# A change to a kernel

A Trainium2 kernel in raw Bass. Each change is traced through the code before it is run; then its result is given, and at the end why.

## The inputs

From the reference program:

~~~python
D_MODEL = 1024
BATCH = 1
SEQ = 256
DEPTH = 4
MEM_LEN = 256
N_MIXERS = 3
MIX_W = 3 * D_MODEL // 4
XATTN_HEADS = 4
XATTN_W = D_MODEL - MIX_W
XATTN_HD = XATTN_W // XATTN_HEADS
DA_HD = 64
DA_HEADS = MIX_W // (2 * DA_HD)
Q_BLOCK = 128
N_BUCKETS = 32
MAX_DISTANCE = 128
HG_DK = 128
HG_HEADS = MIX_W // HG_DK
HG_DV = MIX_W // HG_HEADS
HG_CHUNK = 64
CONV_W = 3
D_FF = ((8 * D_MODEL // 3 + 255) // 256) * 256
LN_EPS = 1e-5
ALPHA = (2 * DEPTH) ** 0.25
BETA = (8 * DEPTH) ** -0.25
N_ATTN = (DEPTH + 2) // 3
N_HGRN = (DEPTH + 1) // 3
N_CONV = DEPTH // 3
ATTN_IN = 3 * MIX_W + XATTN_W
HGRN_IN = 5 * MIX_W + XATTN_W
CONV_IN = 3 * MIX_W + XATTN_W
kernel_name = 'hybrid_diffattn_hgrn2_shortconv_encoder'
_drawn_inputs = setup_inputs
def setup_inputs(seed: int = 0) -> dict:
    key = jax.random.key(seed)
    ks = jax.random.split(key, 18)
    def nrm(k, shape, scale):
        return jax.random.normal(k, shape, jnp.float32) * scale
    return {
        'x': nrm(ks[0], (BATCH, SEQ, D_MODEL), 1.0),
        'mem': nrm(ks[1], (BATCH, MEM_LEN, D_MODEL), 1.0),
        'rel_bias': nrm(ks[2], (N_BUCKETS, DA_HEADS), 0.5),
        'attn_w_in': nrm(ks[3], (N_ATTN, D_MODEL, ATTN_IN), D_MODEL ** -0.5),
        'attn_lambda': nrm(ks[4], (N_ATTN, 4, DA_HD), 0.1),
        'attn_subln': 1.0 + nrm(ks[5], (N_ATTN, 2 * DA_HD), 0.02),
        'hgrn_w_in': nrm(ks[6], (N_HGRN, D_MODEL, HGRN_IN), D_MODEL ** -0.5),
        'hgrn_lower_bound': 1.0 + nrm(ks[7], (DEPTH, 2, MIX_W), 0.1),
        'hgrn_norm': 1.0 + nrm(ks[8], (N_HGRN, MIX_W), 0.02),
        'conv_w_in': nrm(ks[9], (N_CONV, D_MODEL, CONV_IN), D_MODEL ** -0.5),
        'conv_w': nrm(ks[10], (N_CONV, CONV_W, MIX_W), CONV_W ** -0.5),
        'mem_w_kv': nrm(ks[11], (DEPTH, D_MODEL, 2 * XATTN_W), D_MODEL ** -0.5),
        'w_o': nrm(ks[12], (DEPTH, D_MODEL, D_MODEL), BETA * D_MODEL ** -0.5),
        'ln_gain': 1.0 + nrm(ks[13], (DEPTH, 2, D_MODEL), 0.02),
        'ln_bias': nrm(ks[14], (DEPTH, 2, D_MODEL), 0.02),
        'ffn_w_up': nrm(ks[15], (DEPTH, D_MODEL, 2 * D_FF), D_MODEL ** -0.5),
        'ffn_conv': nrm(ks[16], (DEPTH, CONV_W, 2 * D_FF), CONV_W ** -0.5),
        'ffn_w_down': nrm(ks[17], (DEPTH, D_FF, D_MODEL), BETA * D_FF ** -0.5),
    }
def setup_inputs(seed=0):
    import zlib
    import numpy as np
    out = dict(_drawn_inputs(seed))
    spreads = {}
    factors = {'attn_subln': 8.0, 'hgrn_lower_bound': 8.0, 'hgrn_norm': 25.421}
    for name, (base, spread) in spreads.items():
        noise = np.random.default_rng([zlib.crc32(name.encode()), seed]).standard_normal(out[name].shape)
        drawn = base * np.exp(spread * noise) if base else spread * noise
        out[name] = __import__('jax').numpy.asarray(drawn.astype(out[name].dtype))
    for name, factor in factors.items():
        out[name] = (out[name] * factor).astype(out[name].dtype)
    return out
~~~

## The kernel

This version passes the check below. Parts that the changes do not touch are left out, as marked.

~~~python
import math
from contextlib import ExitStack
import numpy as np
import concourse.bass as bass
from concourse import mybir
P = 128
SEQ = 256
D = 1024
KT = D // P
TT = SEQ // P
DEPTH = 4
MIX = 768
HEADS = MIX // P
PAIRS = HEADS // 2
XH = 4
XHD = 64
XW = XH * XHD
HD = 64
NB = 32
MAXD = 128
DFF = 2816
GROUPS = DFF // (2 * P)
UPT = 2 * DFF // P
EPS = 1e-5
ALPHA = (2 * DEPTH) ** 0.25
UNIT = 8 * P
WARM_UP = 2
WARM_X = (2, 2)
WARM_NORM = 6
RAW, SPLIT, AHEAD = 5, 5, 4
LEVELS = 8
ALU = mybir.AluOpType
ACT = mybir.ActivationFunctionType
F32 = mybir.dt.float32
F32R = mybir.dt.float32r
U8 = mybir.dt.uint8
AX = mybir.AxisListType.X
def layer_kind(layer):
    return ("attn", "hgrn", "conv")[layer % 3]
def make_schedule():
    chunks, items = [], []
    rounded = set()
    def round_early(u):
        rounded.add(u)
        items.append(("hi", u))
    def split_units(u):
        items.extend([("lo", u)] if u in rounded else [("hi", u), ("lo", u)])
    late = []
    LATER = {"UA": "taps", "UB": "taps"}
    def chunk(form, role, layer, index, between=(), after=(), held=False):
        c = len(chunks)
        chunks.append((form, role, layer, index))
        levels = role in ("FF", "FB", "HQ", "HV", "HG")
        split_units(2 * c + AHEAD)
        items.append(("half", c, 0))
        if levels:
            round_early(2 * c + 1 + AHEAD)
        items.extend(between)
        items.extend(late)
        late.clear()
        if role in LATER:
            late.append((LATER[role], c))
        if not held and c:
            split_units(2 * c + 1 + AHEAD)
        items.append(("half", c, 1))
        if levels:
            round_early(2 * c + 2 + AHEAD)
        items.extend(after)
    items.append(("turn", "x", 0))
    items.append(("turn", "x", 1))
    for u in range(AHEAD):
        split_units(u)
    norms = 0
    for layer in range(DEPTH):
        kind = layer_kind(layer)
        it = lambda name, *a: (name, layer, *a)
        chunk("F", "XQ", layer, 0)
        if layer == 0:
            items.append(("turn", "mem", 0))
            split_units(1 + AHEAD)
        if kind == "attn":
            order = [("F", "QK", h) for h in range(HEADS)] + [("T", "V", 0), ("T2", "V", 1), ("T2", "V", 2)]
            at = {0: [it("xlog", 0), it("xlog", 1)], 1: [it("xexp", 0)], 2: [it("xexp", 1), it("xprob", 0)],
                  3: [it("xprob", 1)], 5: [it("log", 0), it("log", 1)],
                  6: [it("exp", 0), it("xturn", 0)], 7: [it("exp", 1), it("xpv", 0)],
                  8: [it("prob", 0), it("xturn", 1)], 9: [it("prob", 1), it("xpv", 1), it("log", 2), it("log", 3), it("turnw", 0)],
                  10: [it("exp", 2)], 11: [it("turnw", 1), it("exp", 3), it("prob", 2)],
                  12: [it("prob", 3)], 13: [it("turnw", 2), it("log", 4), it("log", 5), it("pv", 0), it("pv", 1)],
                  14: [it("ms", 0), it("exp", 4)], 15: [it("turnw", 3), it("tok", 0), it("exp", 5), it("prob", 4)],
                  16: [it("scale", 0), it("prob", 5)], 18: [it("turnw", 4), it("pv", 2), it("pv", 3), it("turnw", 5)],
                  19: [it("pv", 4), it("pv", 5), it("ms", 1), it("tok", 1), it("ms", 2)], 20: [it("scale", 1), it("tok", 2)],
                  21: [it("scale", 2)]}
            at[14].append(("seed", 2 * layer, 0))
            at[16].append(("seed", 2 * layer, 1))
            if layer == 0:
                order[1:1] = [("F", "KM", 0), ("T", "VM", 0)]
                at = {h + 4: row for h, row in at.items()}
                at[0], at[1] = [("turn", "mem", 1)], [("bias_rows",)]
                at[5].append(("prepare",))
        elif kind == "conv":
            order = [("F", "CG", 0), ("F", "CG", 1), ("F", "CB", 0), ("F", "CG", 2), ("F", "CG", 3), ("F", "CB", 1),
                     ("F", "CG", 4), ("F", "CG", 5), ("F", "CB", 2)]
            at = {0: [it("xlog", 0), it("xexp", 0), it("xlog", 1), it("xexp", 1)], 1: [it("xprob", 0), it("xprob", 1)],
                  4: [it("xturn", 0)], 5: [it("xpv", 0)], 8: [it("xturn", 1)], 9: [it("xpv", 1)]}
            at.update({15: [("seed", 2 * layer, 1)], 16: [("seed", 2 * layer, 0)]})
        else:
            order = []
            for p in range(PAIRS):
                order += [("F", "FF", p), ("F", "FB", p), ("F", "HQ", p)]
            order += [("T", "HV", 0), ("T2", "HV", 1), ("T2", "HV", 2)]
            order += [("F", "HG", p) for p in range(PAIRS)]
            at = {0: [it("xlog", 0), it("xexp", 0), it("xlog", 1), it("xexp", 1)], 1: [it("xprob", 0), it("xprob", 1)],
                  4: [it("xturn", 0)], 5: [it("xpv", 0)], 6: [it("xturn", 1)], 7: [it("xpv", 1)]}
            at[26], at[28] = [("seed", 2 * layer, 0)], [("seed", 2 * layer, 1)]
            for p, first in enumerate((7, 14, 21)):
                for n in range(LEVELS + 1):
                    at.setdefault(first + n, []).append(it("level", p, n))
                    if n + 1 < LEVELS:
                        at[first + n].append(it("keys", p, n + 1))
            for p in range(PAIRS):
                c = len(chunks) + 3 * p
                at.setdefault(6 * p + 2, []).append(("gates", c))
                at.setdefault(6 * p + 4, []).append(("gates", c + 1))
                at.setdefault(6 * p + 5, []).append(it("sums", p))
                at.setdefault(6 * p + 6, []).extend([("q0", c + 2), it("queries", p, 0)])
                at.setdefault(6 * p + 7, []).insert(len(at[6 * p + 7]) if p else 0, it("queries", p, 1))
                at.setdefault(2 * (4 * PAIRS + p) + 2, []).append(("outgate", len(chunks) + 4 * PAIRS + p))
            for h, more in {20: [it("hpv", 0)], 22: [it("ms", 0)], 23: [it("tok", 0)], 24: [it("hpv", 1)],
                            25: [it("ms", 1)], 27: [it("tok", 1)], 29: [it("scale", 0)], 30: [it("hpv", 2)],
                            31: [it("ms", 2), it("scale", 1)], 32: [it("tok", 2)], 33: [it("scale", 2)]}.items():
                at.setdefault(h, []).extend(more)
        order += [("O", "WO", (n, pair)) for n, pair in enumerate((3, 0, 1))]
# ... lines 133 to 135 left out
        def close(form, role, index, following):
# ... lines 137 to 139 left out
            last = m == 2 * DEPTH - 1
            items.extend([("half", c, 0), ("stats", m, 0), ("hi", 2 * c - 1 + AHEAD), ("half", c, 1)])
            items.extend([("norm", m, 0), ("lo", 2 * c - 1 + AHEAD), ("hi", 2 * c + AHEAD)])
            items.append(("stats", m, 1))
            items.extend([("norm", m, 1), ("turn", m, 0)] if following else [("norm", m, 1)] if last else
                         [("turn", m, 0), ("norm", m, 1)])
            if following:
                chunks.append(following)
                items.extend([("half", c + 1, 0), ("hi", 2 * c + 1 + AHEAD), ("turn", m, 1, 0), ("lo", 2 * c + AHEAD),
                              ("part", c + 1)])
            elif not last:
                items.extend([("warm",), ("early", c + 1, 0), ("turn", m, 1, 0), ("early", c + 1, 1)])
            if not following:
                items.append(("hi", 2 * c + 1 + AHEAD))
            if not last:
                items.append(("turn", m, 1, 1))
            if following:
                items.append(("half", c + 1, 1))
            else:
                items.append(("lo", 2 * c + AHEAD))
            items.append(("lo", 2 * c + 1 + AHEAD))
            if following:
                split_units(2 * c + 2 + AHEAD)
                split_units(2 * c + 3 + AHEAD)
            norms += 1
        more = layer + 1 < DEPTH
# ... lines 166 to 174 left out
    units = 2 * len(chunks)
    return chunks, [i for i in items if i[0] not in ("hi", "lo") or i[1] < units]
def trunk_kernel(nc, stream, x, mem, rel_bias, ln, lam, subln, lower, hnorm, cconv, fconv,
                 ident_c, onehot_c, masks_c, out):
# ... lines 179 to 187 left out
    for c, (form, role, layer, index) in enumerate(chunks):
# ... lines 189 to 192 left out
    for c, (form, role, layer, index) in enumerate(chunks):
# ... lines 194 to 197 left out
    for pos, item in enumerate(items):
# ... lines 199 to 201 left out
    conv_wide = set(conv_chunks[2:8])
    qk_wide = {c for c, ch in enumerate(chunks) if ch[1] == "QK" and ch[3] < 3 and (ch[2] or ch[3])}
    qk_low = {c: n + 1 for n, c in enumerate(sorted(qk_wide))}
    xq_wide = {c for c, ch in enumerate(chunks) if ch[1] == "XQ" and ch[2]}
    conv_low = {c: n for n, c in enumerate(c for c in conv_chunks if chunks[c][1] == "CG" or c in conv_wide)}
    logit_ord = {pos: n for n, pos in enumerate(p for p, i in enumerate(items) if i[0] in ("xlog", "log"))}
    logit_name = [i[0] for i in items if i[0] in ("xlog", "log")]
    head_logit = [n for n, name in enumerate(logit_name) if name == "log"]
    exp_ord = {pos: n for n, pos in enumerate(p for p, i in enumerate(items) if i[0] in ("xexp", "exp"))}
    logits_of = {item[1]: logit_ord[pos] + 1 for pos, item in enumerate(items) if pos in logit_ord}
    prob_ord = {pos: n for n, pos in enumerate(p for p, i in enumerate(items) if i[0] in ("xturn", "turnw"))}
    prob_pos = {n: pos for pos, n in prob_ord.items()}
    prob_ord.update({pos: n for n, pos in enumerate(p for p, i in enumerate(items) if i[0] in ("xprob", "prob"))})
    xprob_ord = [prob_ord[p] for p, i in enumerate(items) if i[0] == "xprob"]
    EARLY_TURNS = {(m, 1) for m in range(2 * DEPTH - 1)}
    turn_ord = {}
    for item in items:
        if item[0] == "turn":
            turn_ord.setdefault(item[1:3], len(turn_ord))
    early = {item[1] for item in items if item[0] == "early"}
    pair_ord, pv_pos = {}, {}
    side_ord, side_users = {}, ([], [])
    norm_chunk = {}
    last_chunk = None
    for pos, item in enumerate(items):
        name, banks = item[0], ()
        if name == "half":
            last_chunk = item[1]
        elif name == "stats" and item[2] == 0:
            norm_chunk[item[1]] = last_chunk
        if name == "turn" and item[1:3] in EARLY_TURNS:
            banks = ()
        elif name in ("turn", "xturn"):
            banks = (0, 1)
        elif (name == "early" and item[2] == 0 or name == "half" and item[2] == 0 and item[1] not in early) and (
                chunks[item[1]][1] in ("UA", "UB") or item[1] in xq_wide | qk_wide):
            banks = (proj_ord[item[1]] % 2,)
        elif name in ("turnw", "bias_rows"):
            banks = (0,)
        elif name == "scale" and layer_kind(item[1]) == "attn":
            banks = (item[2] % 2,)
        elif name == "pv" and item[2] == 4:
            banks = (0,)
        elif name == "hpv" and item[2] + 1 < PAIRS:
            banks = (1 - level_bank,)
        elif name == "hpv" or name == "scale" and layer_kind(item[1]) == "hgrn":
            banks = (0 if item[2] + 1 == PAIRS else 1,)
        elif name in ("xpv", "scale", "hpv") or (name == "pv" and item[2] % 2 == 0):
            banks = (1,)
        elif name == "level":
            banks = (item[3] % 2,)
            level_bank = item[3] % 2
        if name == "hpv" or (name == "pv" and item[2] % 2 == 0):
            p = item[2] if name == "hpv" else item[2] // 2
            pair_ord[item[1], p] = len(pair_ord)
            pv_pos[item[1], p] = pos
# ... lines 258 to 261 left out
    with ExitStack() as ctx:
        def sb(name, shape, dt=F32):
            return ctx.enter_context(nc.sbuf_tensor(name, shape, dt))
        def sem(name):
            return ctx.enter_context(nc.semaphore(name))
        PAIR = [ctx.enter_context(nc.psum_tensor(f"pair{b}", [P, 2, 512], F32)) for b in range(2)]
        PROJ, SIDE = [t[:, 0, :] for t in PAIR], [t[:, 1, :] for t in PAIR]
        ACC_PAIR = [ctx.enter_context(nc.psum_tensor(f"acc{b}", [P, 2, 512], F32)) for b in range(2)]
        ACC = [t[:, i, :] for t in ACC_PAIR for i in range(2)]
# ... lines 271 to 273 left out
        xT = sb("xT", [P, KT, 2, SEQ], F32R)
        xT_hi, xT_lo = xT[:, :, 0, :], xT[:, :, 1, :]
        memT_hi = sb("memT_hi", [P, KT, SEQ], F32R)
        memT_lo = sb("memT_lo", [P, KT, SEQ], F32R)
        mixT_hi = sb("mixT_hi", [P, KT, SEQ], F32R)
        mixT_lo = sb("mixT_lo", [P, KT, SEQ], F32R)
        x_tok = sb("x_tok", [P, TT, D])
        gains = sb("gains", [P, 2, D])
        xq = sb("xq", [P, 2, SEQ])
        km = sb("km", [P, 2, SEQ])
        vm = sb("vm", [P, 2, XW])
        v_tok = sb("v_tok", [P, TT, MIX])
        ex = sb("ex", [P, 2, 2, 2, SEQ])
        mixed = sb("mixed", [P, 512])
        with ExitStack() as place:
            def here(name, shape, dt=F32):
                return place.enter_context(nc.sbuf_tensor(name, shape, dt))
            prob = here("prob", [P, 2, 2, 2, SEQ])
            xprobT = here("xprobT", [P, 2, 2, SEQ])
        with ExitStack() as place:
            gate = here("gate", [P, PAIRS, 512])
            OD = here("od", [P, PAIRS, 2, 2, P])
        kept = sb("kept", [P, 12 * 256])
        with ExitStack() as place:
            y_tok = here("y_tok", [P, TT, D])
            gT_hi = here("gT_hi", [P, 2, 2, SEQ], F32R)
            gT_lo = here("gT_lo", [P, 2, 2, SEQ], F32R)
            hid = here("hid", [P, 2, 2, SEQ])
            cv = here("cv", [P, 2, 2, SEQ])
            sil = here("sil", [P, 2, SEQ])
            gated = here("gated", [P, 2, SEQ])
            bias = here("bias", [P, HEADS, 384])
            onehot = here("onehot", [NB, 512])
            table = here("table", [NB, HEADS])
            bias_rows = here("bias_rows", [HEADS, 512])
            masks_in = here("masks_in", [P, LEVELS, P])
            lam_w = here("lam_w", [P, 2, 4, HD])
            lam_prod = here("lam_prod", [P, 2, 2, HD])
        with ExitStack() as place:
            here("beside_y", [P, TT, D])
            qk = here("qk", [P, 2, 2, SEQ])
            lg = here("lg", [P, 2, 2, 2, SEQ])
            a_out = here("a_out", [P, PAIRS, 512])
            here("beside_bias", [P, 512 + HEADS * 384])
            probT = here("probT", [P, HEADS, 2, SEQ])
            a_sq = here("a_sq", [P, PAIRS, 512])
        qd = sb("qd", [P, 2, HEADS, SEQ])
        ke = sb("ke", [P, 2, HEADS, SEQ])
        tot = sb("tot", [P, 2, HEADS * SEQ])
        QD, KE, TOT = [[t[:, d] for d in range(2)] for t in (qd, ke, tot)]
        q0 = sb("q0", [P, HEADS, SEQ])
        ksum = sb("ksum", [P, HEADS, SEQ])
        DG = sb("dg", [P, PAIRS, 2, 2, P])
        with ExitStack() as place:
            zeros = here("zeros", [P, 512])
        sig = sb("sig", [P, 2, 512])
        ident = sb("ident", [P, P])
# ... lines 331 to 349 left out
        row_max = sb("row_max", [P, 2, 4])
        neg_max = sb("neg_max", [P, 2, 4])
        row_sum = sb("row_sum", [P, 2, 4])
        row_inv = sb("row_inv", [P, 2, 4])
        ms_sum = sb("ms_sum", [P, PAIRS, 4])
        ms_eps = sb("ms_eps", [P, PAIRS, 4])
        ms_r = sb("ms_r", [P, PAIRS, 4])
        def level_keys(p):
            return ex[:].rearrange("p a b c s -> p (a b c s)")[:, p * 512:(p + 1) * 512]
        def crossed(of, lower, start, count, b):
            other = HEADS * SEQ
            return bass.AP(tensor=of, offset=lower * other + start,
                           ap=[[2 * other, P], [2 * b, count // (2 * b)], [b + (1 - 2 * lower) * other, 2], [1, b]])
        def block_parts(of, p, b, upper, count):
            other = HEADS * SEQ
            return bass.AP(tensor=of, offset=2 * p * SEQ + upper * b,
                           ap=[[2 * other, P], [other + (1 - 2 * upper) * b, 2], [2 * b, SEQ // b],
                               [1 if count else 0, b]])
        def head_out(layer, p):
            return QD[0][:, 2 * p:2 * p + 2, :].rearrange("p h s -> p (h s)") if layer == 1 else a_out[:, p, :]
        def head_sq(layer, p):
            return QD[1][:, 2 * p:2 * p + 2, :].rearrange("p h s -> p (h s)") if layer == 1 else a_sq[:, p, :]
        raw_landed = [sem(f"raw_landed{i}") for i in range(RAW)]
        hi_ready, lo_ready, unit_done = sem("hi_ready"), sem("lo_ready"), sem("unit_done")
        first_hi, first_lo = sem("first_hi"), sem("first_lo")
        acc_done, seeded = sem("acc_done"), sem("seeded")
        x_landed = [sem("x_landed0"), sem("x_landed1a"), sem("x_landed1b")]
        mem_landed, ident_landed = sem("mem_landed"), sem("ident_landed")
        table_landed, small_landed, bias_landed, rows_out = sem("table_landed"), sem("small_landed"), sem("bias_landed"), sem("rows_out")
        gains_landed, out_landed = sem("gains_landed"), sem("out_landed")
        consts_ready = sem("consts_ready")
        turned, turn_hi, turn_lo = sem("turned"), sem("turn_hi"), sem("turn_lo")
        rows_done, rows_ready = sem("rows_done"), sem("rows_ready")
        xq_lower, qk_lower = sem("xq_lower"), sem("qk_lower")
        xq_ready, km_ready, vm_ready = sem("xq_ready"), sem("km_ready"), sem("vm_ready")
        qk_ready, v_ready, value_done = sem("qk_ready"), sem("v_ready"), sem("value_done")
        logits_done, max_ready, exp_ready, prob_ready = sem("logits_done"), sem("max_ready"), sem("exp_ready"), sem("prob_ready")
        xprob_ready = sem("xprob_ready")
        prob_turned, probT_ready = sem("prob_turned"), sem("probT_ready")
        xprob_turned, xprobT_ready = sem("xprob_turned"), sem("xprobT_ready")
        pv_done, xpv_done, sq_ready = sem("pv_done"), sem("xpv_done"), sem("sq_ready")
        ms_eps_ready, ms_r_ready, tok_ready = sem("ms_eps_ready"), sem("ms_r_ready"), sem("tok_ready")
        scale_done, scale_hi, scale_read, mix_ready, xmix_ready = sem("scale_done"), sem("scale_hi"), sem("scale_read"), sem("mix_ready"), sem("xmix_ready")
        lower_out, hid_ready, cv_ready, conv_ready, silu_ready, g_ready = sem("lower_out"), sem("hid_ready"), sem("cv_ready"), sem("conv_ready"), sem("silu_ready"), sem("g_ready")
        var_ready, rstd_ready, x_ready = sem("var_ready"), sem("rstd_ready"), sem("x_ready")
        sig_ready, sig_used, off_ready = sem("sig_ready"), sem("sig_used"), sem("off_ready")
# ... lines 396 to 402 left out
        scratch = nc.dram_tensor("bias_scratch", [HEADS, 512], F32, kind="Internal").ap()
        out_dram = out.rearrange("b (t p) d -> p (b t) d", p=P)
        x_dram = x.rearrange("b (t p) d -> p (b t) d", p=P)
        mem_dram = mem.rearrange("b (t p) d -> p (b t) d", p=P)
        small = [(onehot, onehot_c), (table, rel_bias), (masks_in, masks_c), (fconv_w, fconv),
                 (cconv_w, cconv), (hnorm_w, hnorm), (subln_w, subln), (lower_w, lower)]
        SMALL = 16 * (len(small) - 2 + 1)
        def first_of(layer, roles):
            return next(c for c, ch in enumerate(chunks) if ch[2] == layer and ch[1] in roles)
        load_gains = {}
        for layer in range(DEPTH):
            load_gains[first_of(layer, ("XQ",)) + 8] = 2 * layer
            load_gains[first_of(layer, ("UA",)) + 8] = 2 * layer + 1
        def act_of(form, role, layer, index):
            if role in ("KM", "VM"):
                return [lambda k, s: memT_hi[:, k, s], lambda k, s: memT_lo[:, k, s]]
            if role == "WO":
                return [lambda k, s: mixT_hi[:, 2 * index[1] + k, s], lambda k, s: mixT_lo[:, 2 * index[1] + k, s]]
            if role == "DN":
                g = index[1] % 2
                return [lambda k, s: gT_hi[:, g, k, s], lambda k, s: gT_lo[:, g, k, s]]
            return [lambda k, s: xT_hi[:, k, s], lambda k, s: xT_lo[:, k, s]]
        def norms_before(layer, role):
            return 2 * layer + (1 if role in ("UA", "UB") else 0)
        def proj_read(n):
            c = proj_chunk[n]
            form, role, layer, index = chunks[c]
            u = role_ord[c]
            return {"XQ": lambda: (xq_ready, u + 1), "KM": lambda: (km_ready, u + 1), "VM": lambda: (vm_ready, u + 1),
                    "QK": lambda: (qk_ready, u + 1), "V": lambda: (v_ready, value_ord[layer, index] + 1),
                    "HV": lambda: (v_ready, value_ord[layer, index] + 1),
                    "UA": lambda: (hid_ready, 2 * u + 1), "UB": lambda: (hid_ready, 2 * u + 2),
                    "FF": lambda: (sig_ready, sig_ord[c] + 1), "FB": lambda: (sig_ready, sig_ord[c] + 1),
                    "HQ": lambda: (sig_used, sig_ord[c] + 1), "HG": lambda: (sig_used, sig_ord[c] + 1),
                    "CG": lambda: (prod_ready, u + 1), "CB": lambda: (gb_read, u + 1)}[role]()
        def values_of(layer, p):
            return value_ord[layer, 0 if p == 0 else 2] + 1
        def logits_read(n):
            return (exp_ready if logit_name[n] == "xlog" else max_ready), n + 1
        def side_read(b, n):
# ... lines 443 to 447 left out
            if name in ("half", "early"):
                return proj_read(proj_ord[item[1]])
            if name == "xturn":
                return xprobT_ready, 2 * u + k + 1
            if name == "scale":
                return (mix_ready, PAIRS * item[1] + item[2] + 1) if layer_kind(item[1]) == "attn" else (scale_read, item[2] + 1)
            if name == "level":
                return (off_ready, item[2] + 1) if item[3] == LEVELS else (level_read[item[2]], item[3] + 1)
            if name in ("pv", "hpv"):
                return sq_ready, pair_ord[item[1], item[2] if name == "hpv" else item[2] // 2] + 1
            return {"bias_rows": rows_ready, "turnw": probT_ready, "xpv": xmix_ready}[name], u + 1
        def scale_hi_count(layer, p):
            return sum(1 for i in items if i[0] == "scale" and layer_kind(i[1]) == "attn" and i[1:] <= (layer, p))
        def x_count(m, t, h):
            return 2 * (TT * m + t) + h + 1
        def side_bank(pos, k=0):
            return SIDE[side_ord[pos, k][0]]
        def turn_bank(pos, b):
            return ACC[b] if items[pos][1:3] in EARLY_TURNS else side_bank(pos, b)
        def turn_parts(item):
            return range(2) if len(item) == 3 else item[3:]
        block = ctx.enter_context(nc.Block())
        @block.sync
        def _(sp):
            sp.dma_start(x_tok[:, 0], x_dram[:, 0]).then_inc(x_landed[0], 16)
            sp.dma_start(ident[:], ident_c).then_inc(ident_landed, 16)
            for h in range(2):
                at = slice(h * 512, (h + 1) * 512)
                sp.dma_start(x_tok[:, 1, at], x_dram[:, 1, at]).then_inc(x_landed[1 + h], 16)
            def load_unit(u):
                sp.dma_start(raw[:, u % RAW, :], stream[u // 2, :, (u % 2) * UNIT:(u % 2 + 1) * UNIT]).then_inc(
                    raw_landed[u % RAW], 16)
            for u in range(4):
                load_unit(u)
            for dst, src in small[:2]:
                sp.dma_start(dst[:], src).then_inc(table_landed, 16)
            load_unit(4)
            sp.dma_start(y_tok[:], mem_dram).then_inc(mem_landed, 16)
            def load_small(n):
                if n < len(small):
                    dst, src = small[n]
                    sp.dma_start(dst[:], src).then_inc(small_landed, 16)
                elif n == len(small):
                    sp.dma_start(lam_w[:], bass.AP(tensor=lam.tensor, offset=0, ap=[[0, P], [1, 2 * 4 * HD]])).then_inc(
                        small_landed, 16)
            def load_bias():
                sp.dma_start(bias[:], bass.AP(tensor=scratch.tensor, offset=1,
                                              ap=[[1, P], [512, HEADS], [1, 384]])).then_inc(bias_landed, 16)
            for u in range(RAW, 2 * nchunks):
                c = u // 2
                sp.wait_ge(lo_ready, u - RAW + 1)
                load_unit(u)
                load_small(2 + u - RAW)
                if u % 2 == 0 and c in load_gains:
                    m = load_gains[c]
                    if m >= 1:
                        sp.wait_ge(x_ready, x_count(m - 1, 1, 1))
                    sp.dma_start(gains[:], bass.AP(tensor=ln.tensor, offset=m * 2 * D,
                                                   ap=[[0, P], [1, 2 * D]])).then_inc(gains_landed, 16)
                if u == RAW + 6:
                    sp.wait_ge(rows_ready, 1)
                    sp.dma_start(scratch, bias_rows[:]).then_inc(rows_out, 16)
                if u == RAW + 8:
                    sp.wait_ge(rows_out, 16)
                    load_bias()
                if u == 2 * first_of(2, ("CG",)) + 16:
                    sp.wait_ge(x_ready, x_count(3, 1, 1))
                    load_bias()
            for t in range(TT):
                for h in range(2):
                    at = slice(h * 512, (h + 1) * 512)
                    sp.wait_ge(x_ready, x_count(2 * DEPTH - 1, t, h))
                    sp.dma_start(out_dram[:, t, at], x_tok[:, t, at]).then_inc(out_landed, 16)
            sp.wait_ge(out_landed, 16 * 2 * TT)
        @block.tensor
        def _(pe):
            def side(pos, k=0):
                b, n = side_ord[pos, k]
                if n:
                    pe.wait_ge(*side_read(b, n - 1))
                return SIDE[b]
            def logits_banks(pos):
                n = logit_ord[pos]
                if n >= 2:
                    pe.wait_ge(*logits_read(n - 2))
                return ACC[2 * (n % 2)], ACC[2 * (n % 2) + 1]
            def half(c, i, pos, begun=False):
# ... lines 535 to 541 left out
                else:
                    pe.wait_ge(lo_ready, 2 * c + (2 if final or c in early else i + 1))
                slot = (2 * c + i) % SPLIT
                if i == 0:
# ... lines 546 to 557 left out
                    else:
                        n = norms_before(layer, role)
                        xT_turned = 4 if n == 0 else 8 + 4 * n
                        if not begun and c not in early:
                            pe.wait_ge(turn_lo, xT_turned - 1 if form == "F" else xT_turned)
                    if form != "O" and (begun or c not in early):
                        n = proj_ord[c]
                        if n >= 2:
                            pe.wait_ge(*proj_read(n - 2))
                if role in ("UA", "UB") and (begun or c in early):
                    t = 0 if begun else 1
                    tok = slice(t * P, (t + 1) * P)
                    for ii, first in [(i, 0), (i, KT // 2)] if begun else [(0, 0), (1, 0), (0, KT // 2), (1, KT // 2)] if i == 0 else []:
# ... lines 571 to 573 left out
                        for k in range(first, first + KT // 2, 2):
# ... lines 575 to 577 left out
                            for kk in (k, k + 1):
                                last = pe.matmul(bank[:, tok], w_lo[:, slot, kk * P:(kk + 1) * P], xT[:, kk, 0, tok],
                                                 start=False, stop=(kk == KT - 1), skip_group_check=True)
                    if not begun:
                        if i == 0:
                            last.then_inc(unit_done, 2)
# ... lines 584 to 656 left out
                else:
                    def add(c, ks, t, h):
                        b_hi, b_lo = act_of(*chunks[c])
                        n, tok, dst, at = chunks[c][3][0], slice(t * P, (t + 1) * P), ACC[2 * t + h][:], slice(h * 512, h * 512 + 512)
                        for k in ks:
                            slot = (2 * c + k) % SPLIT
                            end = n == chunks_of_sum - 1 and k == 1
                            pe.matmul(dst, b_hi(k, tok), w_hi[:, slot, at], start=False, stop=False, skip_group_check=True)
                            pe.matmul(dst, b_hi(k, tok), w_lo[:, slot, at], start=False, stop=False, skip_group_check=True)
                            last = pe.matmul(dst, b_lo(k, tok), w_hi[:, slot, at], start=False, stop=end, skip_group_check=True)
                        return last
# ... lines 668 to 684 left out
                    if held:
                        return
                if not begun:
                    last.then_inc(unit_done, 1)
            def idle_work(count):
                for _ in range(count):
                    pe.matmul(ACC[0][:], zeros[:, 0:P], zeros[:], start=True, stop=True)
            pe.wait_ge(consts_ready, 3)
            idle_work(WARM_UP)
            for pos, item in enumerate(items):
# ... lines 695 to 710 left out
                elif name == "turn":
                    what, t = item[1:3]
                    if what in ("x", "mem"):
                        pe.wait_ge(ident_landed, 16)
                        pe.wait_ge(x_landed[t] if what == "x" else mem_landed, 16)
                        src = x_tok if what == "x" else y_tok
                    else:
                        src = x_tok
                    for b in turn_parts(item):
                        if item[1:3] not in EARLY_TURNS:
                            side(pos, b)
                        bank = turn_bank(pos, b)
# ... lines 723 to 730 left out
                    if what == "x":
                        idle_work(WARM_X[t])
                elif name == "bias_rows":
                    bank = side(pos, 0)
                    pe.wait_ge(table_landed, 32)
                    pe.matmul(bank[0:HEADS, :], table[:], onehot[:], start=True, stop=True).then_inc(rows_done, 1)
                elif name == "xlog":
                    layer, pr = item[1:]
                    pe.wait_ge(xq_ready, layer + 1)
                    pe.wait_ge(km_ready, layer + 1)
                    banks = logits_banks(pos)
                    for i in range(2):
                        for t in range(TT):
                            last = pe.matmul(banks[i][:, t * SEQ:(t + 1) * SEQ],
                                             xq[64 * i:64 * i + 64, pr, t * P:(t + 1) * P],
                                             km[64 * i:64 * i + 64, pr, :], start=t == 0, stop=True, skip_group_check=True)
                    last.then_inc(logits_done, 1)
                elif name == "log":
                    layer, h = item[1:]
                    u = ordinal[pos]
# ... lines 751 to 757 left out
                    last.then_inc(logits_done, 1)
                elif name == "xturn":
                    n = prob_ord[pos]
                    pe.wait_ge(xprob_ready, ordinal[pos] + 1)
                    for i in range(2):
                        bank = side(pos, i)
                        for k in range(2):
                            for t in range(TT):
                                last = pe.transpose(bank[:, k * SEQ + t * P:k * SEQ + (t + 1) * P],
                                                    prob[:, n % 2, i, t, k * P:(k + 1) * P], ident[:])
                        last.then_inc(xprob_turned, 1)
                elif name == "turnw":
                    n = prob_ord[pos]
                    pe.wait_ge(prob_ready, ordinal[pos] + 1)
                    bank = side(pos)
                    for k in range(2):
                        for t in range(TT):
                            last = pe.transpose(bank[:, k * SEQ + t * P:k * SEQ + (t + 1) * P],
                                                prob[:, n % 2, 0, t, k * P:(k + 1) * P], ident[:])
                    last.then_inc(prob_turned, 1)
                elif name == "xpv":
                    layer, pr = item[1:]
                    u = ordinal[pos]
                    pe.wait_ge(xprobT_ready, 2 * u + 2)
                    pe.wait_ge(vm_ready, layer + 1)
                    bank = side(pos)
                    for i in range(2):
                        for k in range(2):
                            last = pe.matmul(bank[64 * i:64 * i + 64, 0:SEQ],
                                             vm[:, k, (2 * pr + i) * XHD:(2 * pr + i + 1) * XHD],
                                             xprobT[:, i, k, :], start=(k == 0), stop=(k == 1))
                    last.then_inc(xpv_done, 1)
                elif name == "pv":
                    layer, h = item[1:]
                    u = ordinal[pos]
                    pe.wait_ge(probT_ready, u + 1)
                    pe.wait_ge(v_ready, values_of(layer, h // 2))
                    bank = side(pos) if h % 2 == 0 else side_bank(pv_pos[layer, h // 2])
                    for t in range(TT):
                        at = ((h % 2) * TT + t) * P
                        for k in range(2):
                            last = pe.matmul(bank[:, at:at + P], probT[:, h, k, t * P:(t + 1) * P],
                                             v_tok[:, k, h * P:(h + 1) * P], start=(k == 0), stop=(k == 1))
                    if h % 2:
                        last.then_inc(pv_done, 1)
                elif name == "hpv":
                    layer, p = item[1:]
                    pe.wait_ge(off_ready, p + 1)
                    pe.wait_ge(level_read[p], LEVELS)
# ... lines 807 to 849 left out
        def _(act):
            def round_unit(u):
                act.wait_ge(raw_landed[u % RAW], 16 * (u // RAW + 1))
                if u >= SPLIT:
                    act.wait_ge(unit_done, u - SPLIT + 1)
                if u == 0:
                    nc.scalar.activation(w_hi[:, 0, 0:512], raw[:, 0, 0:512], ACT.Copy).then_inc(first_hi, 1)
                    nc.scalar.activation(w_hi[:, 0, 512:UNIT], raw[:, 0, 512:UNIT], ACT.Copy).then_inc(hi_ready, 1)
                    return
                nc.scalar.activation(w_hi[:, u % SPLIT, :], raw[:, u % RAW, :], ACT.Copy).then_inc(hi_ready, 1)
            def post(c):
# ... lines 861 to 865 left out
                if form == "T2":
# ... lines 867 to 872 left out
                    return
                if role != "CB" or c in conv_wide:
                    act.wait_ge(unit_done, 2 * c + 2)
                if c in xq_wide:
# ... lines 877 to 959 left out
            for pos, item in enumerate(items):
# ... lines 961 to 983 left out
                elif name == "seed":
                    m, t = item[1], item[2]
                    if m % 2:
                        act.wait_ge(turn_lo, 8 + 4 * m)
                    if layer_kind(m // 2) == "conv" and m % 2 == 0:
                        act.wait_ge(*proj_read(max(proj_ord[c] for c in conv_wide if proj_ord[c] % 2 == t)))
                    if m % 2 == 0:
                        act.wait_ge(*logits_read(logits_of[m // 2] - (2, 1)[t]))
                    for h in range(2):
# ... lines 993 to 996 left out
                        nc.scalar.activation(ACC[2 * t + h][:], x_tok[:, t, h * 512:(h + 1) * 512], ACT.Copy,
                                             scale=ALPHA).then_inc(seeded, 1)
                elif name == "bias_rows":
                    act.wait_ge(rows_done, 1)
                    nc.scalar.activation(bias_rows[:], side_bank(pos)[0:HEADS, :], ACT.Copy).then_inc(
                        rows_ready, 1)
                elif name in ("xexp", "exp"):
                    n = exp_ord[pos]
                    if n >= 2 and logit_name[n - 2] == "xlog":
                        act.wait_ge(xprob_ready, logit_name[:n - 1].count("xlog"))
                    act.wait_ge(max_ready, n + 1)
                    for i in range(2):
                        for t in range(TT):
                            j = 2 * i + t
                            src = (ACC[2 * (n % 2) + i][:, t * SEQ:(t + 1) * SEQ] if name == "xexp"
                                   else lg[:, n % 2, i, t, :])
                            last = nc.scalar.activation(ex[:, n % 2, i, t, :], src, ACT.Exp,
                                                        bias=neg_max[:, n % 2, j:j + 1],
                                                        accum_out=row_sum[:, n % 2, j:j + 1])
                    last.then_inc(exp_ready, 1)
                elif name == "xturn":
                    u = ordinal[pos]
                    for i in range(2):
                        act.wait_ge(xprob_turned, 2 * u + i + 1)
                        if u >= 1:
                            act.wait_ge(xpv_done, u)
                        nc.scalar.activation(xprobT[:, i], side_bank(pos, i)[:].rearrange(
                            "p (k s) -> p k s", k=2), ACT.Copy).then_inc(xprobT_ready, 1)
                elif name == "turnw":
                    h, u = item[2], ordinal[pos]
                    act.wait_ge(prob_turned, u + 1)
                    nc.scalar.activation(probT[:, h], side_bank(pos)[:].rearrange(
                        "p (k s) -> p k s", k=2), ACT.Copy).then_inc(probT_ready, 1)
                elif (name == "pv" and item[2] % 2) or name == "hpv":
                    p = item[2] // 2 if name == "pv" else item[2]
                    act.wait_ge(pv_done, pair_ord[item[1], p] + 1)
                    bank = side_bank(pv_pos[item[1], p])
                    nc.scalar.activation(head_out(item[1], p), bank[:], ACT.Copy)
                    for j in range(4):
                        at = slice(j * P, (j + 1) * P)
                        last = nc.scalar.activation(head_sq(item[1], p)[:, at], bank[:, at], ACT.Square,
                                                    accum_out=ms_sum[:, p, j:j + 1])
                    last.then_inc(sq_ready, 1)
                elif name == "scale" and layer_kind(item[1]) == "attn":
                    layer, p = item[1:]
                    act.wait_ge(scale_done, ordinal[pos] + 1)
                    nc.scalar.activation(mixT_hi[:, 2 * p:2 * p + 2, :], side_bank(pos)[:].rearrange("p (a s) -> p a s", a=2),
                                         ACT.Copy, scale=sub_gain[:, min(layer, 1):min(layer, 1) + 1]).then_inc(scale_hi, 1)
                elif name == "keys":
# ... lines 1046 to 1050 left out
                elif name == "level" and item[3] == LEVELS:
                    p = item[2]
                    act.wait_ge(level_done[p], LEVELS + 1)
                    nc.scalar.activation(OD[:, p], side_bank(pos)[:].rearrange(
                        "p (i k s) -> p i k s", i=2, k=2), ACT.Copy).then_inc(off_ready, 1)
        @block.vector
        def _(dve):
            v = nc.vector
            steps = [0]
            def link(ins):
                steps[0] += 1
                ins.then_inc(dve_step, 1)
                dve.wait_ge(dve_step, steps[0])
# ... lines 1064 to 1077 left out
            def split(hi, lo, src, done):
                link(v.tensor_copy(hi, src))
                v.tensor_tensor(lo, src, hi.bitcast(F32), ALU.subtract).then_inc(done, 1)
            def taps(dst, src, weights):
                for i in range(len(dst)):
                    last = v.scalar_tensor_tensor(dst[i][:, 1:SEQ], src[i][:, 0:SEQ - 1], weights(0, i),
                                                  dst[i][:, 1:SEQ], ALU.mult, ALU.add)
                link(last)
                for i in range(len(dst)):
                    last = v.scalar_tensor_tensor(dst[i][:, 0:SEQ - 1], src[i][:, 1:SEQ], weights(2, i),
                                                  dst[i][:, 0:SEQ - 1], ALU.mult, ALU.add)
                return last
            def two(ap):
                return ap.rearrange("p (a s) -> p a s", a=2)
# ... lines 1092 to 1133 left out
            def first_queries(c):
                p, bank = chunks[c][3], PROJ[proj_ord[c] % 2]
                dve.wait_ge(sig_ready, sig_ord[c] + 1)
                v.scalar_tensor_tensor(q0[:, 2 * p:2 * p + 2, :], two(bank[:]), P ** -0.5, two(sig[:, 0, :]), ALU.mult,
                                       ALU.mult).then_inc(sig_used, 1)
            def outgate(c):
                dve.wait_ge(sig_ready, sig_ord[c] + 1)
                v.tensor_tensor(gate[:, chunks[c][3], :], PROJ[proj_ord[c] % 2][:], sig[:, 0, :], ALU.mult).then_inc(sig_used, 1)
            def key_sums(layer, p):
                mine = slice(2 * p, 2 * p + 2)
                dve.wait_ge(sig_used, sig_ord[first_of(layer, ("FF",)) + 3 * p + 1] + 1)
                v.tensor_tensor(ksum[:, mine, :], KE[0][:, mine, :], KE[1][:, mine, :], ALU.add).then_inc(fw_ready[p], 1)
            def queries(layer, p, d):
                mine = slice(2 * p, 2 * p + 2)
                dve.wait_ge(sig_used, sig_ord[first_of(layer, ("FF",)) + 3 * p + 2] + 1)
                v.tensor_tensor(QD[d][:, mine, :], q0[:, mine, :], two(TOT[d][:, 512 * p:512 * p + 512]), ALU.mult).then_inc(
                    fw_ready[p], 1)
# ... lines 1151 to 1167 left out
            def grow_blocks(p, n):
                b = 2 ** (n - 1)
                def parts(of, upper, count):
                    return block_parts(of, p, b, upper, count)
                dve.wait_ge(fw_ready[p], 3 * n)
                v.tensor_tensor(parts(ke, 0, b), parts(ke, 0, b), parts(tot, 1, 0), ALU.mult).then_inc(fw_ready[p], 1)
                v.tensor_tensor(parts(qd, 1, b), parts(qd, 1, b), parts(tot, 0, 0), ALU.mult).then_inc(fw_ready[p], 1)
                dve.wait_ge(fw_ready[p], 3 * n + 2)
                whole = bass.AP(tensor=tot, offset=2 * p * SEQ, ap=[[2 * HEADS * SEQ, P], [HEADS * SEQ, 2], [2 * b, SEQ // b]])
                lower = bass.AP(tensor=tot, offset=2 * p * SEQ + b, ap=[[2 * HEADS * SEQ, P], [HEADS * SEQ, 2], [2 * b, SEQ // b]])
                v.tensor_tensor(whole, whole, lower, ALU.mult).then_inc(fw_ready[p], 1)
# ... lines 1179 to 1208 left out
            for pos, item in enumerate(items):
# ... lines 1210 to 1249 left out
                    def centre(h):
                        at = slice(h * 512, (h + 1) * 512)
                        link(v.scalar_tensor_tensor(y_tok[:, t, at], ACC[2 * t + h][:], mean_var[:, t, 0:1], gains[:, 0, at],
                                                    ALU.subtract, ALU.mult))
                    def scale(h):
                        at = slice(h * 512, (h + 1) * 512)
                        v.scalar_tensor_tensor(x_tok[:, t, at], y_tok[:, t, at], rstd[:, t:t + 1], gains[:, 1, at],
                                               ALU.mult, ALU.add).then_inc(x_ready, 1)
# ... lines 1258 to 1308 left out
                elif name == "xpv":
                    kt = 2 * PAIRS + item[2]
                    dve.wait_ge(xpv_done, ordinal[pos] + 1)
                    split(mixT_hi[:, kt, :], mixT_lo[:, kt, :], side_bank(pos)[:, 0:SEQ], xmix_ready)
                elif name == "ms":
# ... lines 1314 to 1361 left out
            def link(ins):
                steps[0] += 1
                ins.then_inc(pool_step, 1)
                pool.wait_ge(pool_step, steps[0])
# ... lines 1366 to 1381 left out
    def tiles(w, cols):
        for i, col in enumerate(cols):
            yield i, w[:, col:col + P].reshape(KT, P, P).transpose(1, 0, 2).reshape(P, KT * P)
    for c, (form, role, layer, index) in enumerate(chunks):
# ... lines 1386 to 1423 left out
    return np.eye(P, dtype=np.float32), onehot, masks
def kernel(**inputs):
# ... lines 1426 to 1443 left out
    args = {k[3:]: nc.dram_tensor(k, v.shape, mybir.dt.from_np(v.dtype), kind="ExternalInput").ap()
            for k, v in arrays.items()}
    out = nc.dram_tensor("out_0", (1, SEQ, D), F32, kind="ExternalOutput").ap()
# ... lines 1447 to 1450 left out
~~~

## The check

Each version is built for the chip and then run in the instruction-level simulator with its race detector on. The run must end, and the outputs must be finite and agree with the reference within bounds. A version can fail by a data race, a semaphore race, a deadlock, NaN or inf, wrong values, a read of memory that it has not written, or a refusal by the build. The simulator fills memory that was never written with NaN and refuses most reads of bytes that still belong to an earlier tile.

## Change 1, to the kernel above

~~~diff
--- before.py
+++ after.py
@@ -51,7 +51,8 @@
         c = len(chunks)
         chunks.append((form, role, layer, index))
         levels = role in ("FF", "FB", "HQ", "HV", "HG")
-        split_units(2 * c + AHEAD)
+        if c:
+            split_units(2 * c + AHEAD)
         items.append(("half", c, 0))
         if levels:
             round_early(2 * c + 1 + AHEAD)
@@ -77,6 +78,7 @@
         chunk("F", "XQ", layer, 0)
         if layer == 0:
             items.append(("turn", "mem", 0))
+            split_units(AHEAD)
             split_units(1 + AHEAD)
         if kind == "attn":
             order = [("F", "QK", h) for h in range(HEADS)] + [("T", "V", 0), ("T2", "V", 1), ("T2", "V", 2)]
@@ -101,7 +103,7 @@
             order = [("F", "CG", 0), ("F", "CG", 1), ("F", "CB", 0), ("F", "CG", 2), ("F", "CG", 3), ("F", "CB", 1),
                      ("F", "CG", 4), ("F", "CG", 5), ("F", "CB", 2)]
             at = {0: [it("xlog", 0), it("xexp", 0), it("xlog", 1), it("xexp", 1)], 1: [it("xprob", 0), it("xprob", 1)],
-                  4: [it("xturn", 0)], 5: [it("xpv", 0)], 8: [it("xturn", 1)], 9: [it("xpv", 1)]}
+                  4: [it("xturn", 0)], 5: [it("xturn", 1)], 8: [it("xpv", 0), it("xpv", 1)]}
             at.update({15: [("seed", 2 * layer, 1)], 16: [("seed", 2 * layer, 0)]})
         else:
             order = []
@@ -236,7 +238,7 @@
         elif (name == "early" and item[2] == 0 or name == "half" and item[2] == 0 and item[1] not in early) and (
                 chunks[item[1]][1] in ("UA", "UB") or item[1] in xq_wide | qk_wide):
             banks = (proj_ord[item[1]] % 2,)
-        elif name in ("turnw", "bias_rows"):
+        elif name in ("turnw", "bias_rows") or name == "xpv" and item[2] == 0 and layer_kind(item[1]) != "hgrn":
             banks = (0,)
         elif name == "scale" and layer_kind(item[1]) == "attn":
             banks = (item[2] % 2,)
@@ -289,7 +291,7 @@
             def here(name, shape, dt=F32):
                 return place.enter_context(nc.sbuf_tensor(name, shape, dt))
             prob = here("prob", [P, 2, 2, 2, SEQ])
-            xprobT = here("xprobT", [P, 2, 2, SEQ])
+            xprobT = here("xprobT", [P, 2, 2, 2, SEQ])
         with ExitStack() as place:
             gate = here("gate", [P, PAIRS, 512])
             OD = here("od", [P, PAIRS, 2, 2, P])
@@ -479,10 +481,10 @@
                     raw_landed[u % RAW], 16)
             for u in range(4):
                 load_unit(u)
+            sp.dma_start(y_tok[:], mem_dram).then_inc(mem_landed, 16)
             for dst, src in small[:2]:
                 sp.dma_start(dst[:], src).then_inc(table_landed, 16)
             load_unit(4)
-            sp.dma_start(y_tok[:], mem_dram).then_inc(mem_landed, 16)
             def load_small(n):
                 if n < len(small):
                     dst, src = small[n]
@@ -785,7 +787,7 @@
                         for k in range(2):
                             last = pe.matmul(bank[64 * i:64 * i + 64, 0:SEQ],
                                              vm[:, k, (2 * pr + i) * XHD:(2 * pr + i + 1) * XHD],
-                                             xprobT[:, i, k, :], start=(k == 0), stop=(k == 1))
+                                             xprobT[:, u % 2, i, k, :], start=(k == 0), stop=(k == 1))
                     last.then_inc(xpv_done, 1)
                 elif name == "pv":
                     layer, h = item[1:]
@@ -1018,9 +1020,9 @@
                     u = ordinal[pos]
                     for i in range(2):
                         act.wait_ge(xprob_turned, 2 * u + i + 1)
-                        if u >= 1:
-                            act.wait_ge(xpv_done, u)
-                        nc.scalar.activation(xprobT[:, i], side_bank(pos, i)[:].rearrange(
+                        if u >= 2:
+                            act.wait_ge(xpv_done, u - 1)
+                        nc.scalar.activation(xprobT[:, u % 2, i], side_bank(pos, i)[:].rearrange(
                             "p (k s) -> p k s", k=2), ACT.Copy).then_inc(xprobT_ready, 1)
                 elif name == "turnw":
                     h, u = item[2], ordinal[pos]
~~~

### Trace

1. Hunks in order.
 - `chunk`: `split_units(2 * c + AHEAD)` is skipped for c = 0; this moves unit 4's hi/lo items.
 - After `("turn", "mem", 0)`: `split_units(AHEAD)` puts unit 4 back.
 - Conv `at` table (layer 2): xturn 1 moves from slot 8 to 5, xpv 0 from 5 to 8, xpv 1 from 9 to 8.
 - Side banks: xpv 0 goes from SIDE[1] to SIDE[0] in attn and conv layers.
 - `xprobT`: shape [P,2,2,SEQ] becomes [P,2,2,2,SEQ], 4096 to 8192 bytes per partition.
 - sync: the `y_tok` load from `mem_dram` moves ahead of the table loads and unit 4.
 - tensor xpv: reads `xprobT[:, u % 2, i, k, :]`.
 - scalar xturn: waits `xpv_done` at u-1 from u = 2 on, and writes `xprobT[:, u % 2, i]`.

2. Unit order. Previously the items ran units 0..3, 4, half(0,0), half(0,1), turn mem 0, 5. Now they run 0..3, half(0,0), half(0,1), turn mem 0, 4, 5. Since `if not held and c` already skipped the second split for c = 0, chunk 1 still begins with unit 6. Each unit appears once, in rising order, so counts on `hi_ready` and `lo_ready` keep their meaning.

3. Could the later unit 4 starve the tensor engine? Chunk 0 uses units 0 and 1, whose largest printed wait is `lo_ready` 2; chunk 1 uses 2 and 3; unit 4 belongs to chunk 2 (KM). In `round_unit`, u = 4 has no `unit_done` wait because SPLIT = 5; u = 5 waits `unit_done` 1, which comes from half(0,0). Now turn mem 0 precedes unit 4 on the converting engines. On PE it follows half(0,1) and needs `mem_landed` and the side banks freed from the x turns. None of these depends on unit 4. On sync, unit 5 waits `lo_ready` 1 and unit 6 waits 2, both from units ahead of the mem turn. No cycle appears. The body of `lo_unit` is left out.

4. DMA reorder. `mem_landed` receives one DMA and is waited at 16; `table_landed` receives two and is waited at 32; `raw_landed[4]` has its own semaphore. The Trainium skill's DMA page says that issue order does not give completion order, so the question is whether a consumer relied on it. Each uses its own full count, so none does.

5. Where does the larger `xprobT` lie? The first `place` held prob (2·2·2·256·4 = 8192 bytes) plus xprobT 4096, 12288 in all. It is released; gate (6144) plus OD (6144) reuse the 12288; then `kept` (12·256·4 = 12288) takes that range for good. With released space handed out again, the enlarged xprobT covers 8192..16384, and `xprobT[:, 1]` covers 12288..16384, beyond `kept`. Next come `y_tok` and `beside_y`, each 8192. So the new half aliases `y_tok[:, 0, :]`, exactly 4096 bytes. This is the place to test; the total does not rise, because later places reach further.

6. Who touches `y_tok`? The printed users are the mem load, the mem turns and the norm's `centre` and `scale`. u runs 2·layer + pr, so odd u is always pair 1.
 - Layer 0, u = 1: PE transposes mem 0 after chunk 0 and mem 1 at slot 0; `xturn 1` is at slot 8 + 4 = 12. ACT writes only after `act.wait_ge(xprob_turned, 2 * u + i + 1)`, an increment on a later PE transpose. The skill's tensor page says matmuls complete in program order, and a transpose is a matmul there, so the mem reads are done. The mem DMA was awaited through `mem_landed` before those reads.
 - Next norm, m = 0: DVE writes `y_tok[:, 0, at]` in `centre`. DVE earlier ran xpv item 1 with `dve.wait_ge(xpv_done, ordinal[pos] + 1)`, count 2, so PE has finished with `xprobT[:, 1]`.

7. The reverse direction, layer 1, u = 3: `scale` reads y_tok and increments `x_ready` on completion. Those x_tok values are turned for the FFN, whose norm in turn feeds XQ, xlog, exp and the xturn that ACT awaits. Norm m = 1 reads are thus behind `xprob_turned` 7. Layers 2 (u = 5) and 3 (u = 7) repeat this with norms 3 and 5; the last norm follows xpv 7 through the same DVE wait. Alias ordered both ways as far as printed.

8. Reuse wait on xprobT. At u = 2, `xpv_done` 1 means xpv 0 finished, the last reader of slot 0; at u = 5 the wait is 4, xpv 3 finished, reader of slot 1; at u = 7 it is 6, xpv 5. u = 0 and 1 are first uses. Each writer writes i = 0,1 and k = 0,1, which is what PE reads after `xprobT_ready` 2u + 2. Writer and reader both index `u % 2`.

9. Does the dropped, stronger ACT wait protect something else? It told ACT that xpv u-1 was over. Later ACT writes to overlays, such as OD, wait on PE counts (`level_done`) from instructions after the xpv. xprobT itself needs only the u-2 reader.

10. Conv layer banks. Slot 4: xturn 0 takes both sides. Slot 5: xturn 1 waits, per side, `(xprobT_ready, 2 * u + k + 1)` with u = 4, counts 9 and 10, signalled by ACT's earlier xturn. xprob 1 was at slot 1, so its prob slot is filled. Slot 8: xpv 0 in SIDE[0] waits `xprobT_ready` 11 for the bank and 10 for data; xpv 1 in SIDE[1] waits 12. DVE reads `side_bank(pos)`, the same lookup. Engines keep item order and these counts, like `xpv_done` 4 for u = 5, come from earlier items, so none of these waits is on a later item of its own queue.

11. Does moving these disturb `kept`? `xprobT[:, 0]` is live through slots 4 to 8, where before the range was live to 9; prob slot 1 is released at 5 instead of 8. No use of `kept`'s range here ends later than before. No printed line writes `kept`.

12. Attn banks. xturn 0 (0,1), xpv 0 (0), xturn 1 (0,1), xpv 1 (1), turnw 0 (0). xturn 1's side 0 now waits `xmix_ready` for xpv 0; previously its side 1 did. Its side 1 waits xturn 0's copy. `turnw 0` follows xturn 1's side 0 copy. Every handover has a completion count, so no two engines share a bank. In hgrn the new condition is false and xpv stays in bank 1. The assignment into `side_ord` is left out, but one-bank users existed already and `side(pos)` uses k = 0.

13. Counting by occurrence: in conv, xturn 0,1 and xpv 0,1 remain in pair order, so `ordinal` and `prob_ord` match. `mixT` tiles 6 and 7 are still written before WO (3), which follows all nine conv chunks. The new operands are ordinary F32 slices with contiguous rows; all start on element boundaries.

14. No fault follows from the printed lines. The riskiest access is ACT's write into `xprobT[:, 1]` over `y_tok[:, 0, :]`; `act.wait_ge(xprob_turned, 2 * u + i + 1)` closes it before, and `dve.wait_ge(xpv_done, ordinal[pos] + 1)` after. What remains open is an unseen user of `y_tok` or special handling in `lo_unit`. The forecast is that it passes.

Verdict before the run: it passes the check (chance of passing: 83 in 100).

### Result

The version failed with a data race.

~~~text
RaceCondition: Single-core race (core 0)
WRITE(qd) without proper synchronization with prior op WRITE(xprobT) which is Activation instruction #326, but this WRITE is only synchronized with Activation instructions through #324.
Prior Instruction I-10070 : ACT Activation wait:S[xpv_done]>=2 out=[dt.float32@xprobT_set+1024:[[2048, 128], [1, 512]]] in=[dt.float32@pair0_set+512:[[1024, 128], [1, 512]], 0, 1, 0] func=ActivationFunctionType.Copy  update:S[xprobT_ready]++1
Current Instruction I-12841 : DVE TensorTensor wait:S[sig_used]>=3 out=[dt.float32@qd_set:[[3072, 128], [1, 512]]] in=[dt.float32@q0_set:[[1536, 128], [1, 512]], dt.float32@tot_set:[[3072, 128], [1, 512]]] op=AluOpType.mult  update:S[fw_ready0]++1
~~~

## Trying a fix

The message sets the DVE write of `qd` against Activation #326, the copy into `xprobT_set+1024` that waits for `xpv_done` 2: u = 3, i = 0, in layer 1. Released places are reused, so `qd` starts right after `kept`, at byte 12288 from `prob`. The new slot 1 spans 12288 to 16384, the first four heads of `QD[0]`. Slot 6 runs `xturn` 1, then `queries` for p = 0, d = 0; `xpv` 1 reads at slot 7. The DVE wait is only for `sig_used`, so waiting for the copy alone would still overwrite live data. The enlarged `xprobT` set this off. A repair can keep slot 1 unused in hgrn, whose order alternates turn and product anyway, and count slot 0's last reader. This keeps the schedule and the conv reorder.

~~~diff
--- before.py
+++ after.py
@@ -467,4 +467,8 @@
         def turn_bank(pos, b):
             return ACC[b] if items[pos][1:3] in EARLY_TURNS else side_bank(pos, b)
+        def xprob_slot(u):
+            return 0 if layer_kind(u // 2) == "hgrn" else u % 2
+        def xprob_free(u):
+            return max((n + 1 for n in range(u) if xprob_slot(n) == xprob_slot(u)), default=0)
         def turn_parts(item):
             return range(2) if len(item) == 3 else item[3:]
@@ -788,5 +792,5 @@
                             last = pe.matmul(bank[64 * i:64 * i + 64, 0:SEQ],
                                              vm[:, k, (2 * pr + i) * XHD:(2 * pr + i + 1) * XHD],
-                                             xprobT[:, u % 2, i, k, :], start=(k == 0), stop=(k == 1))
+                                             xprobT[:, xprob_slot(u), i, k, :], start=(k == 0), stop=(k == 1))
                     last.then_inc(xpv_done, 1)
                 elif name == "pv":
@@ -1021,7 +1025,7 @@
                     for i in range(2):
                         act.wait_ge(xprob_turned, 2 * u + i + 1)
-                        if u >= 2:
-                            act.wait_ge(xpv_done, u - 1)
-                        nc.scalar.activation(xprobT[:, u % 2, i], side_bank(pos, i)[:].rearrange(
+                        if xprob_free(u):
+                            act.wait_ge(xpv_done, xprob_free(u))
+                        nc.scalar.activation(xprobT[:, xprob_slot(u), i], side_bank(pos, i)[:].rearrange(
                             "p (k s) -> p k s", k=2), ACT.Copy).then_inc(xprobT_ready, 1)
                 elif name == "turnw":
~~~

Layer 1 now touches only slot 0, outside `qd`. For u = 2 to 7 the waits are 1, 3, 4, 2, 5 and 6, each the last reader of the slot; u = 5 does not wait for the later `xpv` 4, so no deadlock is added. Space stays the same. Slot 1 still lies over `qd` and `y_tok` in the attn and conv layers. An unseen user of that range in conv is the main risk, and a second race could have been hidden. Chance of passing: 77 in 100.

The patched version passed the check.

The run confirms that confining layer 1 to slot 0 clears the race; it was not run on a chip. It cures the fault: no copy there reaches `qd`, and `xprob_free` orders the reuse of slot 0. Layer 1 gives up the second buffer, so u = 3 waits for `xpv_done` 3 again, and u = 4 for 4. The run showed no second race from the forecast's unseen conv user. That the slot 1 copies of layers 0, 2 and 3 are ordered against every user of `qd` rests on that run, since lines that may use it are left out. No other place to mend shows.

## Why change 1 failed

Writes to shared bytes need an ordering, and a write must also follow the last read of live data. This comes from the message and the code. Before the change, `xprobT` ended where `qd` begins.

A chip could give wrong values: late probabilities would be read as queries by the levels, and queries landing before `xpv` 1 as probabilities. The Trainium skill's overview calls unsynchronised concurrent access a real hazard.

The trace in hindsight. Step 5 went wrong. It found the growth past `kept` and then stopped: "Next come `y_tok` and `beside_y`". It took those temporaries for the only tenants of the added bytes. The rule it had just applied to `kept`, a permanent tensor taking the range of a released `place`, also puts `qd` there, because every place between `kept` and `qd` is released.

Step 6 then traced only `y_tok`, and step 9 asked only about later ACT writes, so no step tested the DVE write in `queries`. The printed hgrn table would have shown it: slot 6 holds `it("xturn", 1)`, and `6 * p + 6` adds `it("queries", p, 0)` there. Step 7 even reached the failing item, layer 1 with u = 3, but its "Alias ordered both ways as far as printed" weighs it only against norm 1.

Step 14's claim that two waits close the riskiest write covers `y_tok` alone. Its "No fault follows from the printed lines" is false, since the lines that place `qd` and write it are printed. The patched version keeps the larger allocation and steers hgrn away from its second half.

To carry over. When a tensor in a released allocation place grows, list every other tensor, permanent ones included, that falls on the added bytes. Check its writers in each layer for an ordering against the grown tensor's users, and its readers for an ordering against the grown tensor's writers.
